# A change to a kernel

A Trainium2 kernel in Tile. Each change is traced through the code before it is run; then its result is given, and at the end why.

## The inputs

From the reference program:

~~~python
D_MODEL = 1024
BATCH = 1
SEQ = 512
DEPTH = 2
HEAD_DIM = 64
EPS = 1e-6
LRU_WIDTH = D_MODEL // 2
LRU_BLOCKS = 8
LRU_BLOCK = LRU_WIDTH // LRU_BLOCKS
LRU_CONV = 4
LRU_C = 8.0
SB_HEADS = 8
SB_WIDTH = SB_HEADS * HEAD_DIM
Q_BLOCK = 128
N_EVEN_SPLITS = 5
SWA_HEADS = D_MODEL // HEAD_DIM
SWA_KV_HEADS = 4
SWA_GROUP = SWA_HEADS // SWA_KV_HEADS
WINDOW = 128
D_FF = 2816
FFN_CONV = 3
N_EVEN = (DEPTH + 1) // 2
N_ODD = DEPTH // 2
N_MIXERS = 2
N_A = (DEPTH + 1) // 2
N_B = DEPTH // 2
N_SUB = 3
FFN_RES = 0.5
MLA_HEADS = 16
Q_LORA = 384
KV_LORA = 256
QK_NOPE = 64
QK_ROPE = 32
V_HEAD = 64
ROPE_THETA = 10000.0
DIL_GROUPS = ((128, 1), (512, 4), (2048, 16))
N_GROUPS = 3
DIL_HEADS = 16
DIL_HEAD_DIM = 64
DIL_BLOCK = 128
DIL_WIDTH = DIL_HEADS * DIL_HEAD_DIM
N_BUCKETS = 32
MAX_DISTANCE = 2048
_drawn_inputs = setup_inputs
def setup_inputs(seed=0):
    out = dict(first_inputs(seed))
    for name, value in second_inputs(seed + 1).items():
        if name != "x":
            out[name + "_2"] = value
    return out
def setup_inputs(seed=0):
    import zlib
    import numpy as np
    out = dict(_drawn_inputs(seed))
    spreads = {}
    factors = {'norm_mix_g': 8.0,
     'norm_ffn_g': 6.512,
     'ev_conv_b': 3.673,
     'ev_ba': 8.0,
     'ev_bx': 8.0,
     'ev_qn_g': 8.0,
     'ev_kn_g': 8.0,
     'od_qn_g': 8.0,
     'od_kn_g': 8.0,
     'od_sinks': 60.288,
     'ffn_conv_b': 8.0,
     'mla_q_norm_2': 64.0,
     'mla_kv_norm_2': 26.176,
     'norm_pre_2': 8.0,
     'norm_post_2': 8.0,
     'b_mod_2': 8.0,
     'ffn_w_gate_2': 3.416,
     'ffn_w_up_2': 3.176,
     'ffn_w_down_2': 3.186,
     'mla_w_in_2': 3.182,
     'mla_w_q_up_2': 3.504,
     'mla_w_kv_up_2': 3.199,
     'mla_w_o_2': 3.22,
     'dil_w_in_2': 3.238,
     'dil_w_o_2': 3.248,
     'rel_bias_2': 36.19}
    for name, (base, spread) in spreads.items():
        noise = np.random.default_rng([zlib.crc32(name.encode()), seed]).standard_normal(out[name].shape)
        drawn = base * np.exp(spread * noise) if base else spread * noise
        out[name] = __import__('jax').numpy.asarray(drawn.astype(out[name].dtype))
    for name, factor in factors.items():
        out[name] = (out[name] * factor).astype(out[name].dtype)
    return out
~~~

## The kernel

This version passes the check below. Parts that the changes do not touch are left out, as marked.

~~~python
from contextlib import ExitStack
import numpy as np
import concourse.bass as bass
import concourse.tile as tile
from concourse import mybir
F32 = mybir.dt.float32
F32R = mybir.dt.float32r
I32 = mybir.dt.int32
AF = mybir.ActivationFunctionType
ALU = mybir.AluOpType
PSUM = bass.MemoryType.PSUM
DRAM = bass.MemoryType.DRAM
SEQ, D, FF = 512, 1024, 2816
NB = D // 128
NFF = FF // 128
FF_PARTS = ((0, 6), (6, 4), (10, 6), (16, 6))
EPS = 1e-6
NEG = -1e30
ADA_LAG = 3
TWO_PARTS = (2,)
SPREAD = {0: (4, 6)}
END_AFTER = dict(ffn=(0, 1, 2, 4), mixer=(0, 1, 2, 4, 5))
HALVES = (slice(0, 256), slice(256, 512))
FULL = slice(0, 512)
SLOTS = dict(h=16, y=9, o=12, v=8, t=12)
BANKS = dict(A=3, B=2, C=2, D=1)
NRAW = 3
NHL = 4
F1 = ("ffn_w_gate", "ffn_w_up", "ffn_w_down")
F2 = ("ffn_w_gate_2", "ffn_w_up_2", "ffn_w_down_2")
WIDE = [(0, 4, 0, 256), (4, 4, 0, 256)]
HEAD_G = ("ev_qn_g", "ev_kn_g", "od_qn_g", "od_kn_g")
def tok_block(t):
    return lambda z: z[:, t * 128:(t + 1) * 128]
def tok_mod4(c):
    return lambda z: z.rearrange("p (m c) -> p c m", c=4)[:, c, :]
class Net:
    def __init__(self, ctx, tc, a):
        self.tc, self.nc, self.a = tc, tc.nc, a
        pool = lambda name, **k: ctx.enter_context(tc.tile_pool(name=name, bufs=1, **k))
        self.const, self.S, self.W, self.small = pool("const"), pool("s"), pool("w"), pool("small")
        self.psp = pool("psp", space=PSUM)
        self.dram = pool("dram", space=DRAM)
        self.queue, self.work = [], []
        self.n_dma = self.n_work = self.n_used = self.n_ring = 0
        self.raw, self.parts = {}, {}
        self.mod, self.gs, self.pg = {}, {}, {}
        self.flip = 0
        self.hold = True
        self.later_work = None
        self.last_silu = None
    def s(self, tag, name, dt=F32):
        return self.S.tile([128, 512], dt, tag=tag, name=name, bufs=SLOTS[tag])
    def s1(self, name, bufs, n=256):
        return self.S.tile([128, n], F32, tag=name, name=name, bufs=bufs)
    def tiny(self, tag, n, bufs=2, dt=F32):
        return self.small.tile([128, n], dt, tag=tag, name=tag, bufs=bufs)
    def ps(self, tag):
        return self.psp.tile([128, 512], F32, tag=tag, name="ps" + tag, bufs=BANKS[tag])
    def act(self, out, in_, func=AF.Copy, **k):
        return self.nc.scalar.activation(out=out, in_=in_, func=func, **k)
    def stt(self, out, in0, scalar, in1, op0=ALU.mult, op1=ALU.mult):
        self.nc.vector.scalar_tensor_tensor(out=out, in0=in0, scalar=scalar, in1=in1, op0=op0, op1=op1)
    def tt(self, out, in0, in1, op=ALU.mult, eng=None):
        (eng or self.nc.vector).tensor_tensor(out=out, in0=in0, in1=in1, op=op)
    def ts(self, out, in0, s1, s2=None, op0=ALU.mult, op1=None):
        k = {} if op1 is None else dict(op1=op1)
        self.nc.vector.tensor_scalar(out=out, in0=in0, scalar1=s1, scalar2=s2, op0=op0, **k)
    def copy(self, out, in_):
        self.nc.vector.tensor_copy(out=out, in_=in_)
    def mm(self, out, lhsT, rhs, start=True, stop=True, **k):
        self.nc.tensor.matmul(out=out, lhsT=lhsT, rhs=rhs, start=start, stop=stop, **k)
    def mm3(self, out, w, a, start, stop):
        self.mm(out, w[0], a[0], start, False)
        self.mm(out, w[0], a[1], False, False)
        self.mm(out, w[1], a[0], False, stop)
    def split(self, hi, lo, src):
        self.act(hi, src)
        self.tt(lo, src, hi, ALU.subtract)
    def hsplit(self, tag, src):
        hi, lo = self.s(tag, "hi", F32R), self.s(tag, "lo", F32R)
        self.split(hi, lo, src)
        return hi, lo
    def table(self, name, after=None):
        ins = self.nc.scalar.preload_act_table_set(name)
        self.after(ins, after)
        return ins
    def after(self, ins, prev):
        if prev is not None:
            self.tc.add_manual_dep(ins.ins, prev.ins.name, mybir.DependencyInfo(
                mybir.DependencyClass.NoSync, mybir.DependencyReason.DATA), reason="order")
    def plan_w(self, name, idx, k0, kt, c0, n, split=None, parts=None, use=True):
        ap = self.a[name]
        for i in idx:
            ap = ap[i]
        ap = ap.rearrange("(j p) n -> p j n", p=128)[:, k0:k0 + kt, c0:c0 + n]
        parts = parts or [(0, kt, c, 128) for c in range(0, n, 128)]
        self.queue.append(dict(ap=ap, kt=kt, n=n, split=split, parts=parts))
        i = len(self.queue) - 1
        if use:
            self.use(*[(i, p) for p in range(len(parts))])
        return i
    def use(self, *pieces):
        self.work += pieces
    def plan_vec(self, sub, vec):
        out = []
        src = self.ada_src[sub].rearrange("(j p) n -> p j n", p=128)
        for h in range(2):
            c0 = (self.ada_col[sub] + vec) * D + h * 512
            out += [dict(ap=src[:, 4 * m:4 * m + 4, c0:c0 + 512], kt=4, n=512, ada=(sub, vec, h, m)) for m in range(2)]
        return out
    def spread(self, ada, q0, w0, head, tail):
        pieces, chunks = self.work[w0:], self.queue[q0:]
        del self.work[w0:], self.queue[q0:]
        n, done, new = max(1, len(pieces) - tail - head), 0, {}
        for k, (i, p) in enumerate(pieces):
            if i not in new:
                new[i] = len(self.queue)
# ... lines 119 to 126 left out
    def _dma(self, i):
        c = self.queue[i]
        t = self.W.tile([128, 2048], F32, tag="raw", name="raw", bufs=NRAW)
        v = t[:, :c["kt"] * c["n"]].rearrange("p (k n) -> p k n", k=c["kt"])
        self.nc.sync.dma_start(out=v, in_=c["ap"])
        self.raw[i] = v
    def _piece(self, i, part):
        c = self.queue[i]
        raw = self.raw[i]
# ... lines 136 to 141 left out
        if self.in_ring(i, part):
            hi = self.W.tile([128, 1024], F32R, tag="whi", name="whi", bufs=NHL)
            lo = self.W.tile([128, 1024], F32R, tag="wlo", name="wlo", bufs=NHL)
        else:
            hi, lo = (self.s(t, "w", F32R) for t in c["parts"][part][4])
        if c["split"]:
            self.parts[i, part] = c["split"](raw, hi, lo, part)
            return
        k0, kt, c0, n = c["parts"][part][:4]
        h = hi[:, :kt * n].rearrange("p (k n) -> p k n", k=kt)
        l = lo[:, :kt * n].rearrange("p (k n) -> p k n", k=kt)
        r = raw[:, k0:k0 + kt, c0:c0 + n]
        self.split(h, l, r)
        self.parts[i, part] = (h, l)
    def in_ring(self, i, part):
        p = self.queue[i].get("parts")
        return part is not None and (self.queue[i]["split"] is not None or len(p[part]) == 4)
    def _ahead(self, n_hl=NHL):
        while self.n_work < len(self.work):
            i, part = self.work[self.n_work]
            ring = self.in_ring(i, part)
            slot = part is not None and not ring
            if ring and self.n_ring >= self.n_used + n_hl or part is not None and n_hl == 0 or slot and self.hold:
                break
            while self.n_dma < min(len(self.queue), i + NRAW):
                self._dma(self.n_dma)
                self.n_dma += 1
            self._piece(i, part)
            self.n_work += 1
            self.n_ring += ring
            self.ada_due()
    def piece(self):
        key = self.order.pop(0)
        self.n_used += self.in_ring(*key)
        self._ahead()
        return self.parts.pop(key)
    def start(self):
        self.order = [w for w in self.work if w[1] is not None]
        self._ahead(0)
    def _ada(self, raw, sub, vec, h, m):
        self.ada_due(m == 0)
# ... lines 183 to 192 left out
        if m:
            self.later_work = (self.n_work + ADA_LAG, lambda: self._ada_sum(acc, sub, vec, h))
    def ada_due(self, now=False):
        if self.later_work and (now or self.n_work >= self.later_work[0]):
            f, self.later_work = self.later_work[1], None
            f()
    def _ada_sum(self, acc, sub, vec, h):
        ps = self.ps("C")
        for g in range(4):
            self.mm(ps[32 * g:32 * g + 32, :128], self.ones[:, :32], acc[:, g * 128:(g + 1) * 128])
        row = self.small.tile([128, 128], F32, tag="adarow", name="adarow", bufs=1)
# ... lines 204 to 215 left out
        if vec == 1:
            self.scaled_gain(sub)
        if vec == 2 and sub >= 4:
            g = self.tiny("pg", 8, bufs=3)
            c0 = self.colbase["norm_post_2"] + (sub - 4) * 8
            self.stt(g, md[:, 16:24], 1.0 if (sub - 4) % 3 == 1 else 0.5, self.cols[:, c0:c0 + 8])
            self.pg[sub] = g
    def plan_first(self, sub):
        src = self.ada_src[sub].rearrange("(j p) n -> p j n", p=128)
        c0 = self.ada_col[sub] * D
        for k in range(NB):
            ap = src[:, k, c0:c0 + 2 * D].rearrange("p (g n) -> p g n", g=4)
            self.queue.append(dict(ap=ap, kt=4, n=512, first=(sub, k)))
            self.work.append((len(self.queue) - 1, None))
# ... lines 230 to 235 left out
        ps = self.first_ps
# ... lines 237 to 248 left out
        by = lambda t: t.rearrange("p (g i) -> p i g", g=4)
        self.tt(by(md[:, :16]), out.rearrange("p (i c) -> p i c", i=4)[:, :, :4], by(self.cols[:, b0:b0 + 16]), ALU.add)
        self.scaled_gain(sub)
    def scaled_gain(self, sub):
        g = self.gs[sub] = self.tiny("gs", 8, bufs=3)
        self.stt(g, self.mod[sub][:, 8:16], 1.0, self.norm_g(sub), ALU.add, ALU.mult)
    def norm_g(self, sub):
        if sub < 4:
            c0 = self.colbase["norm_ffn_g" if sub % 2 else "norm_mix_g"] + sub // 2 * 8
        else:
            c0 = self.colbase["norm_pre_2"] + (sub - 4) * 8
        return self.cols[:, c0:c0 + 8]
    def col(self, name, i=0):
        c = self.colbase[name] + i
        return self.cols[:, c:c + 1]
    def cload(self, tag, name, n=512):
        t = self.s(tag, name)
        self.nc.scalar.dma_start(out=t[:, :n], in_=self.a[name])
        return t
    def setup(self):
        nc, a, cn = self.nc, self.a, self.const
        self.ident = cn.tile([128, 128], F32, name="ident")
# ... lines 271 to 278 left out
        self.cols = cn.tile([128, n], F32, name="cols")
        stage = [self.s("t", "stage") for _ in range((n + 127) // 128)]
        for k, (name, r) in enumerate(vecs):
            t = a[name]
            if len(t.shape) == 2:
                t = t.rearrange("a b -> (a b)")
            elif len(t.shape) == 3:
                t = t.rearrange("a b c -> (a b c)")
            t = t.rearrange("(r p) -> r p", p=128)
# ... lines 288 to 299 left out
        for name in ("blk2", "rev"):
            t = cn.tile([128, 128], F32, name=name)
            nc.gpsimd.dma_start(out=t, in_=a["k_" + name])
            setattr(self, name, t)
        self.ones = cn.tile([128, 128], F32, name="ones")
# ... lines 305 to 307 left out
        silu = cn.tile([128, 16], F32, name="silu_c")
# ... lines 309 to 318 left out
    def columns(self, i):
        r = min(128, self.cols.shape[1] - 128 * i)
        ps = self.ps("C")
        self.nc.tensor.transpose(out=ps[:, :r], in_=self.stage[i][:r, :128], identity=self.ident[:r, :r])
        self.copy(self.cols[:, 128 * i:128 * i + r], ps[:, :r])
    def load_x(self):
        self.x = [self.const.tile([128, 512], F32, name=f"x{j}") for j in range(NB)]
        self.new_acc()
        for t in range(4):
# ... lines 328 to 331 left out
                ps = self.ps("A")
# ... lines 333 to 338 left out
                    if i % 2:
                        self.act(dst, src)
                    else:
                        self.copy(dst, src)
            if t % 2:
                for j in range(NB):
                    self.add_square(t // 2, self.x[j][:, HALVES[t // 2]])
    def store_x(self, half):
        for t in (2 * half, 2 * half + 1):
            for g in range(2):
                ps = self.ps("BC"[g])
                for i in range(4):
                    j = g * 4 + i
                    self.nc.tensor.transpose(out=ps[:, i * 128:(i + 1) * 128],
                                             in_=self.x[j][:, t * 128:(t + 1) * 128], identity=self.ident)
                o = self.s("t", "xout")
                if g:
                    self.act(o, ps)
                else:
                    self.copy(o, ps)
                self.nc.sync.dma_start(out=self.a["out"][0, t * 128:(t + 1) * 128, g * 512:(g + 1) * 512], in_=o)
    def new_acc(self):
        self.acc = [None, None]
    def add_square(self, half, src, bank=None):
        first = self.acc[half] is None
        if bank:
            sq = self.s1("sq", 3)
            self.act(sq, src, AF.Square)
            if first:
                self.acc[half] = self.ps(bank)
            self.sum_features(self.acc[half], sq, first)
        elif first:
            self.acc[half] = self.s1(f"acc{half}", 1)
            self.act(self.acc[half], src, AF.Square)
        else:
            sq = self.s1("sq", 3)
            self.act(sq, src, AF.Square)
            self.tt(self.acc[half], self.acc[half], sq, ALU.add)
    def sum_features(self, ps, sq, first):
        for t in range(2):
            sl = slice(t * 128, (t + 1) * 128)
            self.mm(ps[:, sl], sq[:, sl], self.ones, first and t == 0, True, skip_group_check=True)
    def rstd(self, acc, n=D):
        ps = acc
        if acc.shape[-1] == 256:
            ps = self.ps("C")
            self.sum_features(ps, acc, True)
        m, y, w = self.tiny("rm", 2), self.tiny("ry", 2), self.tiny("rw", 2)
        self.ts(m, ps[:, 0:256:128], 1.0 / n, EPS, ALU.mult, ALU.add)
        self.ts(y.bitcast(I32), m.bitcast(I32), 1, None, ALU.logical_shift_right)
        self.ts(y.bitcast(I32), y.bitcast(I32), -1, 0x5F3759DF, ALU.mult, ALU.add)
        for _ in range(3):
            self.stt(w, m, -0.5, y)
            self.tt(w, w, y)
            self.stt(y, w, 1.5, y, ALU.add, ALU.mult)
        for t in range(2):
            d = self.s1("diag", 2, 128)
            self.ts(d, self.ident, y[:, t:t + 1])
            self.mm(ps[:, 256 + t * 128:256 + (t + 1) * 128], self.ones, d, False, True, skip_group_check=True)
        return ps[:, 256:512]
    def modulate(self, sub, half, rb=None):
        if half == 0:
            self.h = ([self.s("h", f"hh{j}", F32R) for j in range(NB)], [self.s("h", f"hl{j}", F32R) for j in range(NB)])
        gs, md, sl = self.gs[sub], self.mod[sub], HALVES[half]
        rb = self.rstd(self.acc[half]) if rb is None else rb
        for j in range(NB):
            u = self.s1("u", 3)
            hh, hl = self.h[0][j][:, sl], self.h[1][j][:, sl]
            self.stt(u, self.x[j][:, sl], gs[:, j:j + 1], rb)
            self.act(hh, u, AF.Identity, bias=md[:, j:j + 1])
            self.stt(hl, u, md[:, j:j + 1], hh, ALU.add, ALU.subtract)
    def proj(self, out, w, acts, kts=range(NB), sl=FULL):
        for i, k in enumerate(kts):
            self.mm3(out[:, sl], (w[0][:, i, :], w[1][:, i, :]), (acts[0][k][:, sl], acts[1][k][:, sl]),
                     i == 0, i == len(kts) - 1)
    def proj_halves(self, outs, acts, kts=range(NB)):
        ws = [self.piece() for _ in outs]
        for sl in HALVES:
            for out, w in zip(outs, ws):
                self.proj(out, w, acts, kts, sl)
    def proj_next(self, tag, acts, kts=range(NB)):
        w = self.piece()
        ps = self.ps(tag)
        self.proj(ps, w, acts, kts)
        return ps
    def value_half(self, p, ws, acts, tb, tag, ptag):
        kts = [(k0 + i, w[0][:, i, :], w[1][:, i, :]) for k0, w in ws for i in range(w[0].shape[1])]
        ps = self.ps(ptag)
        for i in range(2):
            cut = tb(2 * p + i)
            o = ps[:, i * 256:(i + 1) * 256]
            for n, (k, wh, wl) in enumerate(kts):
                h, l = cut(acts[0][k]), cut(acts[1][k])
                self.mm(o, h, wh, n == 0, False)
                self.mm(o, h, wl, False, False)
                self.mm(o, l, wh, False, n == len(kts) - 1)
        v = self.s(tag, "v")
        self.act(v, ps)
        return [v[:, :256], v[:, 256:]]
    def values_from(self, ws, acts, tb=tok_block, tag="v", ptag="A"):
        return [v for p in range(2) for v in self.value_half(p, ws, acts, tb, tag, ptag)]
    def values(self, acts, tb=tok_block, tag="v", ptag="A"):
        w0 = self.piece()
        w1 = self.piece()
        return self.values_from([(0, w0), (4, w1)], acts, tb, tag, ptag)
    def pair_and_values(self, acts):
        outs = [self.ps("A"), self.ps("A")]
        w = [self.piece() for _ in range(4)]
        v = []
        for p, sl in enumerate(HALVES):
            for i in range(2):
                self.proj(outs[i], w[i], acts, sl=sl)
            v += self.value_half(p, [(0, w[2]), (4, w[3])], acts, tok_block, "v", "B")
        return outs, v
    def plan_out(self, name, idx, k0, kt):
        for c in range(4):
            self.plan_w(name, idx, k0, kt, c * 256, 256)
    def plan_last(self, name, idx, k0, kt):
        if kt == 4:
            for c in range(4):
                self.plan_w(name, idx, k0, 4, c * 256, 256, parts=WIDE[:1])
            return
        n, tags = 1024 // (kt - 4), ["vt"] * NB
        ring = lambda k: [self.plan_w(name, idx, k, kt - 4, c, n, parts=[(0, kt - 4, 0, n)]) for c in range(0, D, n)]
        if kt == NB:
            ring(k0)
            k0, tags = k0 + 4, ["tt"] * 4 + ["to"] * 4
        for c in range(4):
            self.plan_w(name, idx, k0, 4, c * 256, 256,
                        parts=[(0, 4, i * 128, 128, tags[2 * c + i]) for i in range(2)])
        if kt < NB:
            ring(k0 + 4)
    def plan_mixer_out(self, sub, name):
        if sub in TWO_PARTS:
            self.plan_out(name, (0,), 0, 4)
            self.plan_last(name, (0,), 4, 4)
        else:
            self.plan_last(name, (0,), 0, NB)
    def last_pieces(self, kt):
        out = [[] for _ in range(NB)]
        m = 2 if kt == 4 else 8 // (kt - 4)
        def ring(k0):
            for q in range(NB // m):
                w = self.piece()
                for i in range(m):
                    sl = slice(i * 128, (i + 1) * 128)
                    out[q * m + i].append((k0, (w[0][:, :, sl], w[1][:, :, sl])))
        if kt in (4, NB):
            ring(0)
        if kt > 4:
            for j in range(NB):
                out[j].append((4 if kt == NB else 0, self.piece()))
        if 4 < kt < NB:
            ring(4)
        return out
    def out_part(self, sub, acts, kts, mode, nxt=None):
        if mode in ("first", "mid"):
            for j in range(NB):
                ps = self.proj_next("A", acts, kts)
                self.finish_block(sub, j, ps, FULL, mode)
            return
        self.ada_due(True)
        self.new_acc()
        ws = self.last_pieces(len(kts))
        self.hold = True
        ends = [self.end_half(sub, half, nxt) for half in range(2)]
        for half in range(2):
            sl = HALVES[half]
            for j in range(NB):
                ps = self.ps("A")
                ks = [(k0 + i, w[0][:, i, :], w[1][:, i, :]) for k0, w in ws[j] for i in range(w[0].shape[1])]
                for n, (i, wh, wl) in enumerate(ks):
                    k = kts[i]
                    self.mm3(ps[:, sl], (wh, wl), (acts[0][k][:, sl], acts[1][k][:, sl]), n == 0, n == len(ks) - 1)
                self.finish_block(sub, j, ps, sl, mode)
                if half and j in END_AFTER["mixer" if mode == "only" else "ffn"]:
                    next(ends[0], None)
        for end in ends:
            for _ in end:
                pass
    def finish_block(self, sub, j, ps, sl, mode):
        last = mode in ("last", "only")
        if sub < 4:
            x = self.x[j][:, sl]
            self.stt(x, ps[:, sl], self.mod[sub][:, 16 + j:17 + j], x, ALU.mult, ALU.add)
            if last:
                self.add_square(sl.start // 256, x)
            return
        y = self.y[j][:, sl]
        if mode in ("first", "only"):
            self.act(y, ps[:, sl])
        else:
            self.tt(y, ps[:, sl], y, ALU.add)
        if last:
            self.add_square(sl.start // 256, y)
    def end_half(self, sub, half, nxt):
        sl = HALVES[half]
        if sub >= 4:
            rb = self.rstd(self.acc[half])
            self.acc[half] = None
            yield
            for j in range(NB):
                u = self.s1("u", 3)
                x = self.x[j][:, sl]
                self.stt(u, self.y[j][:, sl], self.pg[sub][:, j:j + 1], rb)
                self.tt(x, x, u, ALU.add, self.nc.gpsimd if j % 2 else None)
                if nxt is not None:
                    self.add_square(half, x, "C")
                if j == 3:
                    yield
            yield
        if nxt is None:
            self.store_x(half)
            return
        rb = self.rstd(self.acc[half])
        yield
        self.modulate(nxt, half, rb)
    def mixer_out(self, sub, o, nxt):
        if sub >= 4:
            self.y = [self.s("o", f"y{j}") for j in range(NB)]
        acts = ([], [])
        for k, t in enumerate(o):
            tags = "hh" if sub in TWO_PARTS and k < 4 else "vy"
            hi, lo = (self.s(tag, n, F32R) for tag, n in zip(tags, ("hi", "lo")))
            self.split(hi, lo, t)
            acts[0].append(hi)
            acts[1].append(lo)
        self.hold = False
        if sub in TWO_PARTS:
            self.out_part(sub, acts, range(4), "first")
            self.out_part(sub, acts, range(4, 8), "last", nxt=nxt)
        else:
            self.out_part(sub, acts, range(NB), "only", nxt=nxt)
    def plan_ffn(self, names, idx):
        for k0, kt in FF_PARTS:
            for c in range(k0, k0 + kt, 2):
                g = self.plan_w(names[0], idx, 0, NB, c * 128, 256, use=False)
                u = self.plan_w(names[1], idx, 0, NB, c * 128, 256, use=False)
                self.use((g, 0), (u, 0), (g, 1), (u, 1))
            (self.plan_last if k0 + kt == NFF else self.plan_out)(names[2], idx, k0, kt)
    def ffn(self, sub, nxt, conv=None):
        self.hold = False
        if sub >= 4:
            self.y = [self.s("y", f"y{j}") for j in range(NB)]
        for k0, kt in FF_PARTS:
            hid = ([], [])
            for b in range(k0, k0 + kt):
                if b == 0:
                    outs = [self.ps(t) for t in "ABAB"]
                    self.proj_halves(outs, self.h)
                if b < 2:
                    psg, psu = outs[2 * b:2 * b + 2]
                else:
                    psg, psu = self.proj_next("A", self.h), self.proj_next("B", self.h)
                s = self.s("t", "act")
                if conv is None:
                    self.last_silu = self.act(s, psg, AF.Silu)
                else:
                    cw = lambda t: self.col("ffn_conv_w", conv * 66 + t * NFF + b)
                    self.act(s, psg, AF.Identity, scale=cw(2), bias=self.col("ffn_conv_b", conv * NFF + b))
                    self.stt(s[:, 1:], psg[:, :511], cw(1), s[:, 1:], ALU.mult, ALU.add)
                    self.stt(s[:, 2:], psg[:, :510], cw(0), s[:, 2:], ALU.mult, ALU.add)
                    self.last_silu = self.act(s, s, AF.Silu)
                self.tt(s, s, psu)
                hi, lo = self.hsplit("o", s)
                hid[0].append(hi)
                hid[1].append(lo)
            self.out_part(sub, hid, range(kt), "first" if k0 == 0 else "last" if k0 + kt == NFF else "mid", nxt=nxt)
    def rsqrt(self, m, y, w, ss, n):
        self.ts(m, ss, 1.0 / n, EPS, ALU.mult, ALU.add)
        self.act(y, m, AF.Ln)
        self.act(y, y, AF.Exp, scale=-0.5)
        self.stt(w, m, -0.5, y)
        self.tt(w, w, y)
        self.stt(y, w, 1.5, y, ALU.add, ALU.mult)
    def head_rstd(self, ps):
        sq = self.s("t", "hsq")
        self.act(sq, ps, AF.Square)
        ss = self.ps("C")
        self.mm(ss, self.blk2, sq)
        m, y, w = self.s("t", "rsm"), self.s("t", "rsy"), self.s("t", "rsw")
        self.rsqrt(m, y, w, ss, 64)
        return y
    def kz_tiles(self, tag):
        out = []
        for e in range(2):
            t = self.s(tag, "kz")
            self.nc.gpsimd.memset(t[64 * (1 - e):64 * (1 - e) + 64, :], 0.0)
            out.append(t)
        return out
    def transpose4(self, blocks, perm=None, tag="t"):
        ps, t, n = self.ps("C"), self.s(tag, "pt"), 128 * len(blocks)
        for i, b in enumerate(blocks):
            self.nc.tensor.transpose(out=ps[:, i * 128:(i + 1) * 128], in_=b,
                                     identity=self.ident if perm is None else perm)
        self.flip ^= 1
        if self.flip:
            self.act(t[:, :n], ps[:, :n])
        else:
            self.copy(t[:, :n], ps[:, :n])
        return t
    def add_max(self, out, ps, bias, m):
        self.nc.vector.tensor_tensor_reduce(out=out, in0=ps, in1=bias, scale=1.0, scalar=-3e38, op0=ALU.add,
                                            op1=ALU.max, accum_out=m)
    def plan_even(self):
        w = lambda c, **k: self.plan_w("ev_w_in", (0,), 0, NB, c, 256, **k)
        for c in (0, 256):
            w(c)
        w(2048, parts=WIDE)
        for c in (512, 768):
            w(c)
        for c in range(2):
            if c:
                w(2304, parts=WIDE)
            q, k = w(1024 + 256 * c, use=False), w(1536 + 256 * c, use=False)
            self.use((q, 0), (k, 0), (q, 1), (k, 1))
        self.plan_mixer_out(0, "ev_w_out")
    def lru_rate(self):
        lam = self.cols[:, self.colbase["ev_lam"]:self.colbase["ev_lam"] + 4]
        e, t, s2, p = (self.tiny(f"lr{i}", 4, 1) for i in range(4))
        self.act(e, lam, AF.Abs)
        self.act(e, e, AF.Exp, scale=-1.0)
        self.ts(t, e, 2.0, None, ALU.add)
        self.nc.vector.reciprocal(out=t, in_=t)
        self.tt(t, t, e)
        self.tt(s2, t, t)
        self.nc.vector.memset(p, 1.0 / 19)
        for k in (17, 15, 13, 11, 9, 7, 5, 3, 1):
            self.tt(p, p, s2)
            self.ts(p, p, 1.0 / k, None, ALU.add)
        self.tt(p, p, t)
        self.ts(e, lam, -1.0, 0.0, ALU.mult, ALU.max)
        self.stt(p, p, 2.0, e, ALU.mult, ALU.add)
        self.ts(p, p, -8.0)
        return p
    def even(self, sub, nxt):
# ... lines 675 to 688 left out
        xc = []
        outs = [self.ps(t) for t in "AABB"]
        self.proj_halves(outs, self.h)
        cl = self.lru_rate()
        for b in range(4):
            ps = outs[b]
            cw = lambda t: self.col("ev_conv_w", t * 4 + b)
            x = self.s("o", "xc")
# ... lines 697 to 703 left out
                ps = self.ps("B")
# ... lines 705 to 732 left out
        for b in range(4):
            ps = self.proj_next("A", self.h)
            g = self.s("o", "gelu")
            ins = self.act(g, ps, AF.Gelu_apprx_tanh)
# ... lines 737 to 741 left out
        def q_keys():
            ps = self.proj_next("C", self.h)
            q = self.s("o", "q")
            self.stt(q, ps, g8, self.head_rstd(ps))
            return q
        def k_keys():
            ps = self.proj_next("C", self.h)
            y = self.head_rstd(ps)
            ks = self.kz_tiles("o")
            for e in range(2):
                sl = slice(64 * e, 64 * e + 64)
                self.stt(ks[e][sl], ps[sl], self.col("ev_kn_g")[sl], y[sl])
            return ks
        cur = (q_keys(), k_keys())
        for p in range(4):
# ... lines 757 to 763 left out
    def stick_logits(self, q, kz):
# ... lines 765 to 768 left out
        for e in range(2):
            for kb in (0, 1, 3, 2):
                i, c0, n = where[e][kb]
                self.mm(banks[i][:, c0:c0 + n], kz[e][:, kb * 128:(kb + 1) * 128], q[:, kb * 128:],
                        start=(kb in (0, 1)) or (kb == 2 and e == 0), skip_group_check=True)
        one = (lambda u: u[:, :128]), [[1, 128]]
        ends = (lambda u: u.rearrange("p (b c) -> p b c", c=128)[:, 0:4:3, :]), [[0, 2], [1, 128]]
        both = (lambda u: u.rearrange("p (e f c) -> p e f c", e=2, f=2)[:, :, 0, :]), [[0, 2], [1, 128]]
        diag = (one, ends, one, ends, both)
        sp = []
        for z, (sel, pat) in zip(banks, diag):
            t = self.s("o", "sp")
            self.act(t, z, AF.Abs)
# ... lines 782 to 788 left out
    def stick_out(self, p, z, v):
        banks, where, diag, sp = z
        for e in range(2):
            for kb in range(4):
                i, c0, n = where[e][kb]
                self.mm(banks[i][:, c0:c0 + n], self.ntri, sp[i][:, c0:c0 + n], start=False, skip_group_check=True)
                for k2 in range(kb + 1, 4):
                    i2, d0, m = where[e][k2]
                    o = c0 + (k2 - kb) * 128
                    self.mm(banks[i][:, o:o + m], self.nones, sp[i2][:, d0:d0 + m], start=False,
                            skip_group_check=True)
        wt = []
        for z, (sel, pat) in zip(banks, diag):
            t = self.s("t", "w")
            zd = sel(z)
# ... lines 804 to 817 left out
    def window_scores(self, q, kz, bias, rq=None, sink=None, stats=None):
        m, sm, nm = self.tiny("wm", 8, 3), self.tiny("wsum", 8, 3), self.tiny("wnm", 8, 3)
        by = lambda t: t.rearrange("p (n e) -> p n e", e=2)
        st = []
        def cuts(n):
            k0 = 0 if n else 128
            return [(slice(e * 256 + k0, (e + 1) * 256), slice(2 * n + e, 2 * n + e + 1)) for e in range(2)]
        def exps(n):
            for sl, i in cuts(n):
                self.act(st[n][:, sl], st[n][:, sl], AF.Exp, bias=nm[:, i], scale=1.0 if rq is None else rq[:, i],
                         accum_out=sm[:, i])
        for n in range(4):
            ps, s = self.ps("B"), self.s("t", "sc")
            k0 = 0 if n else 128
            for e in range(2):
                self.mm(ps[:, e * 256 + k0:(e + 1) * 256], q[:, n * 128:(n + 1) * 128],
                        kz[e][:, (n - 1) * 128 + k0:(n + 1) * 128])
            for e, (sl, i) in enumerate(cuts(n)):
                self.add_max(s[:, sl], ps[:, sl], bias(e)[:, k0:], m[:, i])
            st.append(s)
            c = slice(2 * n, 2 * n + 2)
            if n % 2 and rq is not None:
                c = slice(2 * n - 2, 2 * n + 2)
                self.tt(m[:, c], m[:, c], rq[:, c])
# ... lines 842 to 859 left out
    def window_out(self, st, v, v0, perm=None):
        po = self.ps("D")
        for n in range(4):
            parts = (0, 1) if n else (1,)
            bl = [(e, pr) for pr in parts for e in range(2)]
            pt = self.transpose4([st[n][:, e * 256 + pr * 128:e * 256 + pr * 128 + 128] for e, pr in bl], perm)
            for i, (e, pr) in enumerate(bl):
                self.mm(po[64 * e:64 * e + 64, n * 128:(n + 1) * 128], v[n - 1 + pr][:, v0[e]:v0[e] + 64],
                        pt[:, i * 128:(i + 1) * 128], start=pr == parts[0], stop=pr == 1)
        return po
    def plan_odd(self):
        for c in (1024, 1280, 0, 256, 512, 768):
            self.plan_w("od_w_in", (0,), 0, NB, c, 256, parts=WIDE if c == 1280 else None)
        self.plan_mixer_out(2, "od_w_out")
    def odd(self, sub, nxt):
# ... lines 875 to 880 left out
        self.table("natural_log_exp_and_others", self.last_silu)
        outs, v = self.pair_and_values(self.h)
        kz = []
        for ps in outs:
            kn = self.s("t", "kn")
            self.stt(kn, ps, self.col("od_kn_g"), self.head_rstd(ps))
            for g in range(2):
                ks = self.kz_tiles("o")
                for e in range(2):
                    src, dst = kn[64 * g:64 * g + 64], ks[e][64 * e:64 * e + 64]
                    if e == g:
                        self.copy(dst, src)
                    else:
                        nc.gpsimd.dma_start(out=dst, in_=src)
                kz.append(ks)
        def query():
            ps = self.proj_next("A", self.h)
            q, sq, ss = self.s("o", "q"), self.s("t", "hsq"), self.ps("C")
            self.act(sq, ps, AF.Square)
            self.act(q, ps, scale=g8)
            for n in range(4):
                self.mm(ss[:, n * 128:(n + 1) * 128], sq[:, n * 128:(n + 1) * 128], self.blk2)
            m, y, w = (self.tiny(n, 8, 3) for n in ("qm", "qy", "qw"))
            self.rsqrt(m, y, w, ss[:, ::64], 64)
            return q, y
# ... lines 906 to 919 left out
    def plan_mla(self):
        for c, n in ((0, 256), (256, 256), (512, 160)):
            self.plan_w("mla_w_in_2", (0,), 0, NB, c, n, parts=[(0, 8, 0, 128), (0, 8, n - 128, 128)])
        for qd in range(4):
            kv = self.plan_w("mla_w_kv_up_2", (0,), 0, 2, qd * 512, 512, split=self.split_kv_up, parts=[0, 1])
            q = self.plan_w("mla_w_q_up_2", (0,), 0, 3, qd * 384, 384, split=self.split_q_up, parts=[0, 1], use=False)
            self.use((q, 0), (q, 1))
        self.plan_mixer_out(5, "mla_w_o_2")
    def split_q_up(self, raw, hi, lo, part):
        rv = raw.rearrange("p k (h c) -> p k h c", h=4)
        hv = hi[:, :768].rearrange("p (k n) -> p k n", k=3)
        lv = lo[:, :768].rearrange("p (k n) -> p k n", k=3)
        for e, moves in ((0, ((0, 0, 96), (80, 96, 16), (64, 112, 16))),
                         (1, ((64, 0, 32), (80, 32, 16), (64, 48, 16), (0, 64, 64)))):
            for src, dst, n in moves:
                c = 128 * e + dst
                self.split(hv[:, :, c:c + n], lv[:, :, c:c + n], rv[:, :, 2 * part + e, src:src + n])
        return hv, lv
    def split_kv_up(self, raw, hi, lo, part):
        hv, lv = hi[:, :512], lo[:, :512]
        v4 = lambda t: t.rearrange("p (k h c) -> p k h c", k=2, h=4)
        self.split(v4(hv), v4(lv), raw.rearrange("p k (h t c) -> p k t h c", h=4, t=2)[:, :, part])
        return hv.rearrange("p (k n) -> p k n", k=2), lv.rearrange("p (k n) -> p k n", k=2)
    def latent_norm(self, lat, gain, n):
        acc = [None, None]
        for half in range(2):
            self.new_acc()
            for t in lat:
                self.add_square(half, t[:, HALVES[half]])
            acc[half] = self.acc[half]
        out = ([], [])
        for _ in lat:
            out[0].append(self.s("o", "lath", F32R))
            out[1].append(self.s("o", "latl", F32R))
        for half in range(2):
            sl = HALVES[half]
            rb = self.rstd(acc[half], n)
            for i, t in enumerate(lat):
                u = self.s1("u", 3)
                self.stt(u, t[:, sl], self.col(gain, i), rb)
                self.split(out[0][i][:, sl], out[1][i][:, sl], u)
        return out
    def mla(self, sub, nxt):
        tabs = [self.cload("v", "k_cse"), self.cload("v", "k_cso")]
        mask = self.cload("o", "k_causal")
        lat = []
        outs = [self.ps(t) for t in "AABB"]
        self.proj_halves(outs, self.h)
        for i in range(6):
            ps = outs[i] if i < 4 else self.proj_next("A", self.h)
            t = self.s("t", "lat")
            self.act(t, ps)
# ... lines 972 to 977 left out
        psa, psb = self.ps("B"), self.ps("B")
# ... lines 979 to 986 left out
        def keys_values(qd):
            w = self.piece()
            kf = []
            for pr in range(2):
                ps = self.ps("A")
                self.proj(ps, cut(w, 128 * pr), ckv, range(2))
                for e in range(2):
# ... lines 994 to 997 left out
                    kf.append(t)
            kv[qd] = (kf, self.values_from([(0, self.piece())], ckv))
        def queries():
            w = self.piece()
            out = []
            for e in range(2):
                ps = self.ps("A")
                self.proj(ps, cut(w, 128 * e), cq, range(3))
                t = self.s("h", "q")
                self.tt(t, ps, tabs[e])
                out.append(t)
            return out
# ... lines 1010 to 1042 left out
                ps, s, w, c = self.ps("B"), st[e][n], 128 * (n + 1), slice(4 * e + n, 4 * e + n + 1)
# ... lines 1044 to 1050 left out
    def causal_transposed(self, st):
        blk = lambda n, kb: st[n][:, kb * 128:(kb + 1) * 128]
        ta = self.transpose4([blk(n, 0) for n in range(4)], tag="h")
        tb = self.transpose4([blk(1, 1), blk(2, 1), blk(3, 1), blk(3, 3)], tag="h")
        tc = self.transpose4([blk(2, 2), blk(3, 2)], tag="h")
        return {0: (ta, 0), 1: (tb, 0), 3: (tb, 384), 2: (tc, 0)}
    def plan_dil(self):
        w = lambda g, t, c, n, **k: self.plan_w("dil_w_in_2", (0,), 0, NB, g * 3072 + t * 1024 + c, n, **k)
        for qd in range(4):
            q, k = w(0, 0, qd * 256, 256, use=False), w(0, 1, qd * 256, 256, use=False)
            self.use((q, 0), (k, 0))
            w(0, 2, qd * 256, 256, parts=WIDE)
            self.use((q, 1), (k, 1))
        for qd in range(4):
            for g in (1, 2):
                w(g, 2, qd * 256, 256, parts=WIDE)
            for i in range(2):
                for g in (1, 2):
# ... lines 1069 to 1071 left out
    def dil_bias(self):
# ... lines 1073 to 1077 left out
        self.bias_dram = self.dram.tile([48, 1024], F32, name="biasvec")
# ... lines 1079 to 1085 left out
    def bias_tile(self, g, h, out):
        ap = self.bias_dram
        off = (16 * g + h) * 1024 + (0, 384, 640)[g]
        self.nc.scalar.dma_start(out=out, in_=bass.AP(ap.tensor, ap.offset + off, [[1, 128], [1, out.shape[-1]]]))
    def dil_query(self, ps, g, tag):
        t = self.s(tag, "q")
        src = ps.rearrange("p (m c) -> p c m", c=4) if g else ps.rearrange("p (n i) -> p n i", i=128)
        self.act(t.rearrange("p (n i) -> p n i", i=128)[:, :, ::-1], src, scale=0.125)
        return t
    def dil_keys(self, ps, g, tag):
        ks = self.kz_tiles(tag)
        for e in range(2):
            sl = slice(64 * e, 64 * e + 64)
            dst, src = ks[e][sl], ps[sl]
            if g:
                dst, src = dst.rearrange("p (c m) -> p c m", c=4), src.rearrange("p (m c) -> p c m", c=4)
            if e:
                self.act(dst, src)
            else:
                self.copy(dst, src)
        return ks
    def dilated(self, sub, nxt):
        st0 = self.tiny("st0", 128, 1)
        st0v = st0.rearrange("p (n t h) -> p n t h", n=4, t=2)
        v, qk, bias = {}, {}, {}
        def load0(j):
            bias[j] = self.s("v", "bias0")
            for e in range(2):
                self.bias_tile(0, 2 * j + e, bias[j][:, e * 256:(e + 1) * 256])
        def project0(j):
            if j == 0:
                outs, v[0] = self.pair_and_values(self.h)
                self.dil_bias()
                load0(0)
            else:
                outs = [self.proj_next("A", self.h), self.proj_next("A", self.h)]
            if j + 1 < NB:
                load0(j + 1)
            qk[j] = self.dil_query(outs[0], 0, "o"), self.dil_keys(outs[1], 0, "o")
            if j % 2 == 0 and j:
                v[j // 2] = self.values(self.h)
        u0, st = [], {}
# ... lines 1128 to 1142 left out
        def project12(j):
            if j % 2 == 0:
                v[j // 2] = [self.values(self.h, tok_mod4) for _ in range(2)]
            out = []
            for g in (1, 2):
                q = self.dil_query(self.proj_next("A", self.h), g, "o")
                out.append((q, self.dil_keys(self.proj_next("A", self.h), g, "o")))
            qk[j] = out
        project12(0)
        ps = self.ps("C")
# ... lines 1153 to 1184 left out
                ps, s = self.ps("B"), self.s("t", "sc")
# ... lines 1186 to 1223 left out
        by = lambda t: t.rearrange("p (c m) -> p c m", c=4)
# ... lines 1225 to 1236 left out
def body(tc, a, subs=range(10)):
    subs = list(subs)
    with ExitStack() as ctx:
# ... lines 1240 to 1248 left out
        n.modulate(subs[0], 0, rb[0])
        n._ahead()
        n.modulate(subs[0], 1, rb[1])
        if not subs[0]:
            for i in range(1, len(n.stage)):
                n.columns(i)
        for i, sub in enumerate(subs):
            run(n, sub, subs[i + 1] if i + 1 < len(subs) else None)
def plan(n, subs):
# ... lines 1258 to 1264 left out
    done = {subs[0]}
    for i, sub in enumerate(subs):
        q0, w0 = len(n.queue), len(n.work)
        if sub == 0:
            n.plan_even()
        elif sub == 2:
            n.plan_odd()
        elif sub == 5:
            n.plan_mla()
        elif sub == 8:
            n.plan_dil()
        elif sub < 4:
            n.plan_ffn(F1, (sub // 2,))
        else:
            n.plan_ffn(F2, ((sub - 4) // 3, 0 if (sub - 4) % 3 == 0 else 1))
        for nxt in subs[i + 1:i + (3 if sub not in (0, 2, 5) else 2)]:
            if nxt not in done and (nxt == subs[i + 1] or subs[i + 1] in (2, 5)):
                extra = extra + [c for v in (0, 1, 2) for c in n.plan_vec(nxt, v)]
                done.add(nxt)
        n.spread(extra, q0, w0, *SPREAD.get(sub, (6, 10)))
        extra = []
def run(n, sub, nxt):
    if sub == 0:
        n.even(sub, nxt)
    elif sub == 2:
        n.odd(sub, nxt)
    elif sub == 5:
        n.mla(sub, nxt)
    elif sub == 8:
        n.dilated(sub, nxt)
    else:
        n.ffn(sub, nxt, conv=sub // 2 if sub < 4 else None)
def buckets(dist):
    f = np.float32
    d = np.maximum(dist, 1).astype(f)
    large = 16 + (np.log(d / f(16)) / f(np.log(2048 / 16)) * f(16)).astype(np.int32)
    return np.where(dist < 16, dist, np.minimum(large, 31))
def constants():
# ... lines 1303 to 1323 left out
    k["k_c4"] = np.tile(c2, (4, 1)).astype(f)
    k["k_s4"] = np.tile(s2, (4, 1)).astype(f)
# ... lines 1326 to 1343 left out
def kernel(**inputs):
    import concourse.bacc as bacc
    from concourse.bass_utils import run_bass_kernel_spmd
    nc = bacc.Bacc("TRN2", target_bir_lowering=False, num_devices=1)
    arrays, aps = {}, {}
    for name, value in {**inputs, **constants()}.items():
        v = np.ascontiguousarray(value)
        arrays[f"in_{name}_dram"] = v
        aps[name] = nc.dram_tensor(f"in_{name}_dram", v.shape, mybir.dt.from_np(v.dtype), kind="ExternalInput").ap()
    aps["out"] = nc.dram_tensor("out_0_dram", (1, SEQ, D), F32, kind="ExternalOutput").ap()
# ... lines 1354 to 1358 left out
~~~

## The check

Each version is built for the chip and then run in the instruction-level simulator with its race detector on. The run must end, and the outputs must be finite and agree with the reference within bounds. A version can fail by a data race, a semaphore race, a deadlock, NaN or inf, wrong values, a read of memory that it has not written, or a refusal by the build. The simulator fills memory that was never written with NaN and refuses most reads of bytes that still belong to an earlier tile. Tile gives a tile its slot at its first write; tiles of one tag take their slots in the order in which the code first writes them, while other ready work may be reordered; a deadlock over slots is found when the kernel is built. The race detector takes semaphore waits and drains, with what follows from them, as order. Queue order serves between TensorE's matmuls and transposes, except in the row-tile case below; on another engine it does not order a compute instruction's write after an earlier compute instruction's read, whatever the distance. It also counts as data races, when nothing orders them, two engines on one PSUM bank and 32-partition quadrant, reads included; two matmuls from different row tiles of one tiling mode into one bank and quadrant; and two Pool instructions in which different Q7 cores both read or both write the same 16 partitions, the cores being counted from each operand's start partition. A wait on an engine's compute instruction covers its earlier compute instructions. Most reads of SBUF or PSUM bytes last written under another tensor's name are refused, padding included.

## Change 1, to the kernel above

~~~diff
--- before.py
+++ after.py
@@ -17,6 +17,7 @@
 EPS = 1e-6
 NEG = -1e30
 ADA_LAG = 3
+FIFTH_AFTER = 3
 TWO_PARTS = (2,)
 SPREAD = {0: (4, 6)}
 END_AFTER = dict(ffn=(0, 1, 2, 4), mixer=(0, 1, 2, 4, 5))
@@ -28,6 +29,7 @@
 NHL = 4
 F1 = ("ffn_w_gate", "ffn_w_up", "ffn_w_down")
 F2 = ("ffn_w_gate_2", "ffn_w_up_2", "ffn_w_down_2")
+FIFTH = [(0, 4, 0, 128, "tt"), (4, 4, 0, 128, "tt"), (0, NB, 128, 128)]
 WIDE = [(0, 4, 0, 256), (4, 4, 0, 256)]
 HEAD_G = ("ev_qn_g", "ev_kn_g", "od_qn_g", "od_kn_g")
 def tok_block(t):
@@ -416,6 +418,14 @@
         for sl in HALVES:
             for out, w in zip(outs, ws):
                 self.proj(out, w, acts, kts, sl)
+    def proj_halves5(self, outs, acts):
+        ws = [[(0, self.piece())] for _ in range(4)]
+        ws.append([(0, self.piece()), (4, self.piece())])
+        for sl in HALVES:
+            for out, pieces in zip(outs, ws):
+                ks = [(k0 + i, w[0][:, i, :], w[1][:, i, :]) for k0, w in pieces for i in range(w[0].shape[1])]
+                for n, (k, wh, wl) in enumerate(ks):
+                    self.mm3(out[:, sl], (wh, wl), (acts[0][k][:, sl], acts[1][k][:, sl]), n == 0, n == NB - 1)
     def proj_next(self, tag, acts, kts=range(NB)):
         w = self.piece()
         ps = self.ps(tag)
@@ -513,6 +523,10 @@
                 self.finish_block(sub, j, ps, sl, mode)
                 if half and j in END_AFTER["mixer" if mode == "only" else "ffn"]:
                     next(ends[0], None)
+                if half and j == FIFTH_AFTER:
+                    self.hold = False
+                    self._ahead()
+                    self.hold = True
         for end in ends:
             for _ in end:
                 pass
@@ -572,9 +586,13 @@
     def plan_ffn(self, names, idx):
         for k0, kt in FF_PARTS:
             for c in range(k0, k0 + kt, 2):
-                g = self.plan_w(names[0], idx, 0, NB, c * 128, 256, use=False)
+                parts = FIFTH if c == 2 else None
+                g = self.plan_w(names[0], idx, 0, NB, c * 128, 256, parts=parts, use=False)
                 u = self.plan_w(names[1], idx, 0, NB, c * 128, 256, use=False)
-                self.use((g, 0), (u, 0), (g, 1), (u, 1))
+                if c == 2:
+                    self.use((g, 0), (g, 1), (u, 0), (g, 2), (u, 1))
+                else:
+                    self.use((g, 0), (u, 0), (g, 1), (u, 1))
             (self.plan_last if k0 + kt == NFF else self.plan_out)(names[2], idx, k0, kt)
     def ffn(self, sub, nxt, conv=None):
         self.hold = False
@@ -584,10 +602,12 @@
             hid = ([], [])
             for b in range(k0, k0 + kt):
                 if b == 0:
-                    outs = [self.ps(t) for t in "ABAB"]
-                    self.proj_halves(outs, self.h)
+                    outs = [self.ps(t) for t in "ABABA"]
+                    self.proj_halves5(outs, self.h)
                 if b < 2:
                     psg, psu = outs[2 * b:2 * b + 2]
+                elif b == 2:
+                    psg, psu = outs[4], self.proj_next("B", self.h)
                 else:
                     psg, psu = self.proj_next("A", self.h), self.proj_next("B", self.h)
                 s = self.s("t", "act")
~~~

### Trace

1. The diff, in order.
   - `FIFTH_AFTER = 3` names a block index.
   - `FIFTH` describes three parts of a 256-column gate chunk: k 0..3 and k 4..7 of columns 0..127, each in two tag "t" tiles, and all eight k of columns 128..255 in the ring.
   - `proj_halves5` takes six pieces and writes five PSUM tiles.
   - `out_part` lifts `hold`, calls `_ahead()` and restores `hold` after half 1, j = 3.
   - `plan_ffn` gives chunk c = 2 the new parts and a new work order.
   - `ffn` uses tags "ABABA" for the first five outputs, and block 2 takes `outs[4]` as its gate.

2. Does each piece reach the right output? The work begins (g0,0),(u0,0),(g0,1),(u0,1),(g2,0),(g2,1),(u2,0),(g2,2),(u2,1). `proj_halves5` pops the first six: gate 0, up 0, gate 1, up 1, and the two halves of gate 2. Block 2 then calls `proj_next("B")` and gets (u2,0). Block 3 calls A, then B, and gets (g2,2) and (u2,1). Block 4 starts on the ordinary order of c = 4. `c == 2` occurs only in the first group, since later groups start at 6, 10 and 16. The order matches.

3. Shapes and bounds. The raw tile is 8 x 256 = 2048 floats. For (4,4,0,128), `_piece` cuts `raw[:, 4:8, 0:128]` and writes `hi[:, :512]`, exactly the width of an `s()` tile. `in_ring` sees tuple length 5 and returns False, so `c["parts"][part][4]` is "tt" and yields two F32R tiles. The third part has length 4 and fills 8 x 128 = 1024 ring columns. In the fifth product, `k0 + i` runs 0..3, then 4..7, and n runs 0..7, so stop falls at n = 7. The four others also have eight entries. Every weight byte the matmuls read is written by `split`.

4. Does `start` in half 1 damage half 0? The Trainium skill's PSUM page says the first matmul's flag clears the written-bits of the whole bank in its quadrants, but no data. Within each output, half 0 has ended at n = 7 before half 1 starts, and nothing later accumulates into half 0. The five outputs lie in five banks.

5. PSUM slots: A has 3, B has 2. "ABABA" needs exactly 3 and 2. The next A tile is block 3's gate, which needs the release of `outs[0]`, read by block 0's activation and conv operations. The next B tile is block 2's up, which needs `outs[1]`, read by block 0's product. Neither release depends on the later tile. Hidden ada sums use C in `_ada_sum`. No cycle forms.

6. When are the two "tt" pieces written? Before out_part's new call, `last_pieces` already runs with `hold` False. At its last ring consumption, `n_ring` may reach `n_used + 4`, which admits the next FFN's four ring pieces. The next two items are slot pieces, and neither break condition holds for them. Hence, with an FFN next, they are coded inside `last_pieces`, before `FIFTH_AFTER` takes effect. Item (u2,0) then meets the ring limit. The later `_ahead()` finds that same limit and adds nothing.

7. Does that early coding deadlock tag "t" (12 slots) after an FFN? The last group has kt = 6 and eight "vt" pieces, which hold 8 t slots. Four fifth tiles make 12. Older "act" tiles precede them and are released once their split into tag "o" is done. No t tile is needed between there and the next FFN's "act" except `xout`, which exists only when `nxt is None`, where no fifth piece exists. It fits.

8. After a mixer with mode "only": four "tt" pieces hold 8 slots and four "to" pieces hold 4, together 12. The four fifth tiles must wait. The first two "tt" pieces serve j = 0 and j = 1, and their last readers are the half 1 matmuls. Those need acts, ring pieces coded earlier, and A banks freed by `finish_block`; none needs a fifth tile. So the four slots free after half 1, j = 1, and the fifth tiles follow. Sub 2's last part has four ring pieces and no slot pieces, so it is lighter.

9. Ring slots: `NHL` = 4. `proj_halves5` holds four ring pieces; the fifth output adds none. (u2,0) is coded inside its `piece()` calls and waits for a ring slot. The matmuls that free it need only the six earlier pieces, all coded before it. `n_used` counts only ring keys through `in_ring(*key)`, so the two slot pieces do not skew the limit.

10. Raw slots: `NRAW` = 3. The raw tile of g2 must now survive until (g2,2), coded after (u2,0). Could u2's raw tile need g2's slot? That takes queue index g2 + 3, hence two ada chunks between them. `whi` is first written in code order, so such a wait would form a cycle.

11. The count. An FFN has 45 gate/up pieces, 3 x 8 down pieces and 10 last ones: 79. Head 6 and tail 10 leave 63 positions. Ada chunks are 12 per planned sub, at most 24 here. Head 6 covers all six pieces of `proj_halves5`, including (g2,0) and (g2,1). Part of `spread` is left out, but `n, done` set an even rate of about one chunk per 2.6 pieces, leaving at most one before (u2,0). So u2 is at g2 + 1 or g2 + 2 and fits three slots. A DMA at g2 + 3 may wait for (g2,2), which needs the ring only. No cycle.

12. Does the new `_ahead()` harm a mixer that follows? Sub 2 begins with two 128-wide parts and two WIDE parts, all ring. Sub 5 begins with six ring parts, and sub 8 has 4-tuples throughout its start. The fifth ring item stops the loop before any slot item. `hold` returns to True, so the mixer's own "tt"/"to" pieces still wait for `mixer_out`.

13. Is a fifth piece ever missing at `parts.pop(key)`? `ffn` sets `hold = False` before `proj_halves5`, and each `piece()` runs `_ahead()` first. A held piece would be produced there.

14. Hardware rules and ordering. The new operands are SBUF F32R tiles written by ScalarE and VectorE and read by TensorE; outputs are full-partition PSUM tiles. `outs[4]` is read by ScalarE and, with conv, by VectorE. Both wait on Tile's tracked dependencies for that tensor, which the passing form used for block 2's gate as well. No manual dependency is removed, and the tail of 10 pieces keeps ada completion ahead of `ada_due(True)`.

15. Forecast: a pass. The riskiest new access is the early first write of the four fifth t tiles behind twelve live ones. It is closed by the half 1 loop in `out_part`, whose matmuls release the first "tt" pieces without needing them. The raw lifetime of g2 is the second risk, closed by the ada rate below one per two pieces. What remains is the unseen part of `spread`.

Verdict before the run: it passes the check (chance of passing: 85 in 100).

### Result

The version passed the check.

## Why change 1 passed

A near version deadlocked:

~~~text
DeadlockException: Deadlock detected!
Tile psB_15779 (needed by I-15780, InstMatmult from kernel.py::74) is waiting for a slot of tag 'B' of pool 'psp' (bufs=2); all of that tag's slots are held by psB_15765, psB_15772.
Tile psA_16077 (needed by I-16078, InstMatmult from kernel.py::74) is waiting for a slot of tag 'A' of pool 'psp' (bufs=3); all of that tag's slots are held by psA_15991, psA_16019, psA_16048.
Tile sc_15763 (needed by I-15767, InstCustomDveAnt from kernel.py::660) is waiting for a slot of tag 't' of pool 's' (bufs=12); all of that tag's slots are held by w_15649, w_15650, w_15653, w_15654, w_15659, w_15660, w_15663, w_15664, w_15669, w_15673, w_15679, w_15683.
[cut]
~~~

From that version to this one:

~~~diff
--- before.py
+++ after.py
@@ -527,4 +527,5 @@
                     self.hold = False
                     self._ahead()
+                    self.hold = True
         for end in ends:
             for _ in end:
~~~

The easiest place to break is tag "t", with 12 slots. Ahead of `mixer_out`, `_ahead` must not code a mixer's slot pieces: `slot and self.hold` stops it, and `mixer_out` lifts it with `self.hold = False`. The new block in `out_part` clears `hold` itself. The near version left it cleared, so the next mixer started unguarded.

For a mixer with mode "only", `plan_last` queues four ring pieces, then four "tt" and four "to" pieces. Once the ring allows those four, the slot pieces follow at once and take 4 x 2 + 4 = 12 "t" tiles. The message lists exactly twelve `w_` holders: eight in close pairs, then four single. `sc_15763` waits behind them. Their last readers are the output matmuls, which need the scores. The "B" and "A" waits stand in the same cycle. The mixer is likely `mla`: sub 2 plans no slot pieces, and `sc_15763` is numbered before `psB_15765`, which fits `mla`, where `s` is an already made `st[e][n]`, while the printed "sc" lines of `window_scores` and `dil_scores` make the "B" tile first.

The added `self.hold = True` keeps these pieces back until `mixer_out`. The deciding rule, from the task's statement on Tile and the message, is that a tag's tiles get slots in code order and a slot cycle is a build deadlock.

On a chip. No chip run of this version is shown, and a pass in the simulator leaves that open.

The trace in hindsight. The forecast was right. Step 12 decided it: "`hold` returns to True, so the mixer's own "tt"/"to" pieces still wait for `mixer_out`". The near run confirms that this is the live danger. Step 15 instead ranks the four fifth tiles and the raw tile first, and does not mention `hold`. Recounted: 12 slots in steps 7 and 8, and 45 + 24 + 10 = 79 pieces in step 11, hold. Steps 10 and 11 rested partly on the left-out lines of `spread`. The pass settles, for the build and simulator, the doubts about "t" slots and raw slots.

To carry over. When a change briefly lifts a flag that holds back prefetch, check its value on every path out, and count the slots that the next stage's held pieces would take before its own tiles of that tag are first written.
